# A change to a kernel

A Trainium2 kernel in raw Bass. Each change is traced through the code before it is run; then its result is given, and at the end why.

## The inputs

From the reference program:

~~~python
D_MODEL = 1024
BATCH = 1
SEQ = 256
DEPTH = 1
ATT_Q_HEADS = 8
ATT_KV_HEADS = 2
ATT_HEAD_DIM = 64
WINDOW = 128
ATT_BLOCK = 128
GLA_HEADS = 4
GLA_DK = 64
GLA_DV = 128
GLA_GATE_RANK = 16
GLA_GATE_NORMALIZER = 16.0
GLA_CHUNK = 64
N_EXPERTS = 32
TOP_K = 4
D_EXPERT = 1024
SWIGLU_LIMIT = 7.0
SWIGLU_ALPHA = 1.702
MOE_BLOCK = 128
NORM_EPS = 1e-6
ATT_WIDTH = ATT_Q_HEADS * ATT_HEAD_DIM
ATT_KV_WIDTH = ATT_KV_HEADS * ATT_HEAD_DIM
GLA_K_WIDTH = GLA_HEADS * GLA_DK
GLA_V_WIDTH = GLA_HEADS * GLA_DV
MIX_WIDTH = ATT_WIDTH + GLA_V_WIDTH
IN_SPLITS = (ATT_WIDTH, ATT_KV_WIDTH, ATT_KV_WIDTH, GLA_K_WIDTH, GLA_K_WIDTH, GLA_V_WIDTH, GLA_V_WIDTH, GLA_GATE_RANK)
IN_WIDTH = 2 * ATT_WIDTH + 2 * ATT_KV_WIDTH + 2 * GLA_K_WIDTH + 2 * GLA_V_WIDTH + GLA_GATE_RANK - ATT_WIDTH
HEAD_DIM = 64
NSA_HEADS = 4
NSA_W = NSA_HEADS * HEAD_DIM
NSA_CMP_LEN = 32
NSA_CMP_STRIDE = 16
NSA_CMP_HIDDEN = 256
NSA_SEL_BLOCK = 64
NSA_TOPN = 16
NSA_WINDOW = 512
MOBA_HEADS = 4
BIG = 1e9
def setup_inputs(seed=0):
    out = dict(first_inputs(seed))
    for name, value in second_inputs(seed + 1).items():
        if name != "x":
            out[name + "_2"] = value
    for name, value in third_inputs(seed + 2).items():
        if name != "x":
            out[name + "_3"] = value
    return out
def setup_inputs(seed=0):
    import zlib
    import numpy as np
    out = dict(_drawn_inputs(seed))
    spreads = {}
    factors = {'g_post_mix': 2.821,
     'g_post_ffn': 5.619,
     'sinks': 3.042,
     'b_mlp1': 4.62,
     'b_mlp2': 5.574,
     'c_3': 8.0,
     'w_ada_3': 8.0,
     'b_ada_3': 8.0,
     'norm1_3': 8.0,
     'norm2_3': 8.0,
     'w_in_3': 8.0,
     'w_ret_o_3': 8.0,
     'q_norm_3': 8.0,
     'kv_norm_3': 8.0,
     'w_uq_3': 8.0,
     'w_ukv_3': 8.0,
     'w_mla_o_3': 8.0,
     'w_out_3': 8.0,
     'w_grp_3': 8.0,
     'b_grp_3': 64.0,
     'w_exp_3': 8.0,
     'b_exp_3': 64.0,
     'w1_3': 8.0,
     'w3_3': 8.0,
     'w2_3': 8.0,
     'final_norm_3': 7.933}
    for name, (base, spread) in spreads.items():
        noise = np.random.default_rng([zlib.crc32(name.encode()), seed]).standard_normal(out[name].shape)
        drawn = base * np.exp(spread * noise) if base else spread * noise
        out[name] = __import__('jax').numpy.asarray(drawn.astype(out[name].dtype))
    for name, factor in factors.items():
        out[name] = (out[name] * factor).astype(out[name].dtype)
    return out
~~~

## The kernel

This version passes the check below. Parts that the changes do not touch are left out, as marked.

~~~python
from contextlib import ExitStack
import numpy as np
import concourse.bass as bass
from concourse import mybir
F32 = mybir.dt.float32
ALU = mybir.AluOpType
ACT = mybir.ActivationFunctionType
AX = mybir.AxisListType
P = 128
S = 256
NT = S // P
D = 1024
KT = D // P
# ... lines 14 to 20 left out
SLOTS = 3
SLAB = 4096
BANK = 512
# ... lines 24 to 40 left out
WORK_COLUMNS = QUAD_OF + PASSES3 + 2
NIOTA = 96
BLK, PART = 16, 4
# ... lines 44 to 56 stand in the diff
    first, end, first_slab, release, product, slab = {}, {}, {}, [], 0, 0
    for name, per_slab, extra in STAGES:
        first[name], first_slab[name] = product, slab
# ... lines 60 to 64 left out
        end[name] = product
    return first, end, first_slab, release
# ... lines 67 to 105 left out
def landed_plan():
    at, out = [0] * SLOTS, []
    for name, per_slab, _ in STAGES:
# ... lines 109 to 112 left out
def build(nc, I, out, rel_scratch):
    first, end, first_slab, release = product_plan()
    landed = landed_plan()
    with ExitStack() as ctx:
# ... lines 117 to 120 left out
        ring = sb("ring", [P, SLOTS, SLAB])
        X = sb("X", [P, NT, D])
        H = sb("H", [P, NT, D])
        HTY = sb("HTY", [P, SLAB])
        HT = HTY[:, 0:KT * S].rearrange("p (k s) -> p k s", k=KT)
        Y = HTY[:, KT * S:].rearrange("p (a d) -> p a d", a=NT)
        MOD = sb("MOD", [P, 6, D])
# ... lines 128 to 143 left out
        wr1 = sb("wr1", [P, KT, E1])
        wr3 = sb("wr3", [P, KT, G3 + E3])
# ... lines 146 to 166 left out
        cvec = shaped(cols[:, 0:16], (2, KT))
# ... lines 168 to 171 left out
        csil = shaped(cols[:, 64:80], (2, KT))
        var, std, rstd = stat[:, 64:80], stat[:, 80:96], stat[:, 96:112]
        moment = stat[:, 0:64]
        bnst = stat[:, 128:140]
        att_stat = [{n: stat[:, 144 + 32 * b + 4 * i:148 + 32 * b + 4 * i]
                     for i, n in enumerate(("max", "shift", "sum", "inv", "sink"))} for b in range(2)]
# ... lines 178 to 180 left out
        product_ready, product_free = sem("product_ready"), sem("product_free")
# ... lines 182 to 192 left out
        mix_ready, h2_ready, route_shift, route_exp, gates_ready = (sem(n) for n in (
            "mix_ready", "h2_ready", "route_shift", "route_exp", "gates_ready"))
# ... lines 195 to 197 left out
        m1_turn, m1_turn_read = ([sem(f"m1_{n}{b}") for b in range(2)] for n in ("turn", "turn_read"))
# ... lines 199 to 201 left out
        m3 = {n: sem("m3_" + n) for n in (
            "counted", "listed", "masked", "pick", "pick_back", "gather", "gather_read", "up", "sil", "hidden", "turn",
# ... lines 204 to 207 left out
        y2_ready, relu_ready, x2_ready, u1_ready, cq_ready, rope_ready = (sem(n) for n in (
            "y2_ready", "relu_ready", "x2_ready", "u1_ready", "cq_ready", "rope_ready"))
        ret_scores, ret_decayed, ret_out, ret_copied, ret_ready, mlarope_ready = (sem(n) for n in (
            "ret_scores", "ret_decayed", "ret_out", "ret_copied", "ret_ready", "mlarope_ready"))
        ret_gated, merge_ready, u2_ready, final_ready, mla_ready, convsilu_ready = (sem(n) for n in (
            "ret_gated", "merge_ready", "u2_ready", "final_ready", "mla_ready", "convsilu_ready"))
        att = {n: sem("att_" + n) for n in (
            "scores", "scores_read", "shift", "probs", "turned", "turned_copied", "out", "out_read", "sink")}
        lin = {n: sem("lin_" + n) for n in (
            "cum", "qdiff", "qexp", "queries", "kexp", "keys", "keys_used", "ddiff", "dexp", "sub", "diag", "diag_used", "tiles",
# ... lines 218 to 227 left out
        XG, XS, GPT = carve(512, KT, C1), carve(1024, BANK), carve(1536, S)
# ... lines 229 to 240 left out
        m1_slabs = [shaped(ring[:, j, :], (2, 2 * F1)) for j in range(3)] + [
            MOD[:, 1:5, :].rearrange("p (k m) d -> p k (m d)", k=2), shaped(HTY[:, :], (4, D)), carve(9216, 4, D)]
# ... lines 243 to 246 left out
        flat_h = H.rearrange("p a d -> p (a d)")
# ... lines 248 to 274 left out
        MG1, MG2 = carve(0, NT, D), MOD[:, 0:2, :]
        QNT, QPE, KNT, VV = carve(0, 8, S), carve(2048, 2, 4, S), carve(4096, 8, S), carve(9472, NT, D)
        YM = carve(0, NT, D)
# ... lines 278 to 309 left out
        def bias_of(u, pair):
            kind, t, grp, nk, _ = units[u]
# ... lines 312 to 319 left out
        def values_of(u, kt, h):
            kind, _, grp, _, _ = units[u]
# ... lines 322 to 339 left out
        def slot(s, k, n, off=0):
            return shaped(ring[:, s % SLOTS, off:off + k * n], (k, n))
        n_first, n_consts = 4, 27
        @block.sync
        def _(sp):
# ... lines 345 to 351 left out
            def load(s, dst, src):
                sp.dma_start(dst, src).then_inc(slab_landed[s % SLOTS], 16)
            def column_slabs(w, bounds, view=kpn):
                for lo, hi in zip(bounds, bounds[1:]):
                    s = slab()
                    load(s, slot(s, KT, hi - lo), view(w[:, lo:hi]))
            with nc.allow_non_contiguous_dma("short vectors"):
                for dst, src in ((cvec[:, 0, :], I["c"][0].rearrange("(p k) -> p k", k=KT)),
                                 (cvec[:, 1, :], I["c_3"][0].rearrange("(p k) -> p k", k=KT)),
                                 (ada_bias[0], I["b_ada"][0].rearrange("(n c) -> n c", c=P)), (ident[:, :], I["c_ident"])):
                    sp.dma_start(dst, src).then_inc(first_landed, 16)
            sp.dma_start(X[:, :, :], I["x"][0].rearrange("(a p) n -> p a n", p=P)).then_inc(x_landed, 16)
            def ada_view(ap):
                return ap.rearrange("(p k) n -> p k n", k=KT)
            wide = list(range(0, 6 * D + 1, BANK))
            column_slabs(I["w_ada"][0], wide[:5], ada_view)
            column_slabs(I["w_in"][0], [0, 512, 1024, 1536, 2048, 2320])
            column_slabs(I["w_ada"][0], wide[4:], ada_view)
# ... lines 370 to 375 left out
            sp.wait_ge(product_ready, end["out1"])
            for j in range(3):
                expert_slab(0, j)
            sp.wait_ge(h2_ready, NT)
# ... lines 380 to 393 left out
            for kv in range(2):
                s = slab()
                load(s, slot(s, 16, S), kpn(I["nsa_cmp_w1_2"][0, kv]))
            column_slabs(I["w_ada_3"][0], wide, ada_view)
            column_slabs(I["w_out_2"][0], [0, 512, 1024])
            column_slabs(I["w_ff1_2"][0], list(range(0, FF2 + 1, BANK)))
            for n in range(8):
                s = slab()
                load(s, slot(s, 32, P), kpn(I["w_ff2_2"][0][:, P * n:P * (n + 1)]))
# ... lines 403 to 405 left out
            load(s, slot(s, KT, 320), kpn(w3[:, 4480:4800]))
            for half in range(2):
                load(s, slot(s, KT, 64, 2560)[:, :, 32 * half:32 * half + 32],
# ... lines 409 to 411 left out
            for grp in range(2):
                s = slab()
                load(s, slot(s, 3, 768), kpn(I["w_uq_3"][0][:, 768 * grp:768 * (grp + 1)]))
                pe_cols = kpn(I["w_uq_3"][0]).rearrange("p k (h c) -> p k h c", h=8)
                for half in range(2):
                    dst = shaped(ring[:, s % SLOTS, 2304:3072], (3, 4, 64))[:, :, :, 32 * half:32 * half + 32]
                    c = P + 32 * (1 - half)
                    for k in range(3):
                        load(s, dst[:, k], pe_cols[:, k, 4 * grp:4 * grp + 4, c:c + 32])
            s = slab()
            load(s, slot(s, 2, 2048), kpn(I["w_ukv_3"][0]))
# ... lines 423 to 436 left out
            sp.wait_ge(product_ready, end["out3"])
            for j in range(3):
                expert_slab(0, j)
            sp.wait_ge(u2_ready, NT)
# ... lines 441 to 454 left out
            sp.dma_start(out[0].rearrange("(a p) n -> p a n", p=P), H[:, :, :]).then_inc(stored, 16)
            sp.wait_ge(stored, 16)
        @block.gpsimd
        def _(pool):
            n = [0]
            def const(dst, src):
                n[0] += 1
                pool.dma_start(dst, src).then_inc(consts_landed, 16)
            def row(ap):
                return ap.partition_broadcast(P)
            def vector(v):
                if v >= GVSLOTS:
                    pool.wait_ge(vec_used, v - GVSLOTS + 1)
                name = VECTORS[v]
                src = I[name] if name == "final_norm_3" else I[name][0]
                pool.dma_start(GV[:, v % GVSLOTS, :], row(src)).then_inc(vec_landed[v % GVSLOTS], 16)
            with nc.allow_non_contiguous_dma("short vectors"):
# ... lines 472 to 521 left out
            pool.wait_ge(h2_ready, NT)
# ... lines 523 to 525 left out
            pool.wait_ge(product_ready, end["route1"])
# ... lines 527 to 548 left out
        def _(pe):
# ... lines 550 to 557 left out
            def weights(s):
                pe.wait_ge(slab_landed[s % SLOTS], landed[s])
            def mm_k(o, lhs, rhs, nk, begin=True, end=True):
                for k in range(nk):
                    mm = pe.matmul(o, lhs(k), rhs(k), start=begin and k == 0, stop=end and k == nk - 1)
                return mm
            def turn(src, ready=None):
                for a in range(NT):
                    if ready is not None:
                        pe.wait_ge(ready, a + 1)
                    for half in range(2):
                        b = bank()
                        for k in range(4):
                            mm = pe.transpose(b[:, P * k:P * (k + 1)], src[:, a, P * (4 * half + k):P * (4 * half + k + 1)],
                                              ident[:, :])
                        close(mm)
            def tokens(rhs, width, lhs=HT, nk=KT, tiles=range(NT)):
                if width * NT <= BANK:
                    b = bank()
                    for a in range(NT):
                        mm = mm_k(b[:, a * width:(a + 1) * width], lambda k: lhs[:, k, P * a:P * (a + 1)], rhs, nk)
                    close(mm)
                else:
                    for a in range(NT):
                        b = bank()
                        close(mm_k(b[:, 0:width], lambda k: lhs[:, k, P * a:P * (a + 1)], rhs, nk))
            def features(cols_of, rhs=HT, nk=KT, m=P):
                b = bank()
                for i, c in enumerate(cols_of):
                    if isinstance(c, tuple):
# ... lines 588 to 596 left out
            def wide_stage(name, lhs=HT, width=BANK):
                n_slabs = next(len(per_slab) for stage, per_slab, _ in STAGES if stage == name)
                for i in range(n_slabs):
                    s = first_slab[name] + i
# ... lines 601 to 606 stand in the diff
                weights(s)
                w = slot(s, KT, BANK)
                b = bank()
                for k in range(KT):
# ... lines 611 to 624 left out
            def queries_of(u, pair):
                kind, t, grp, _, _ = units[u]
# ... lines 627 to 630 left out
            def keys_of(u, pair):
                kind, t, grp, nk, _ = units[u]
# ... lines 633 to 635 left out
            def scores(u):
                kind, t, grp, nk, _ = units[u]
# ... lines 638 to 721 left out
            turn(H, h1_ready)
            pe.wait_ge(product_free, end["h1T"])
            s = first_slab["in1"]
            weights(s)
            w = slot(s, KT, BANK)
            features([col(w, 0), col(w, P)])
            features([col(w, 2 * P), col(w, 3 * P)])
            weights(s + 1)
            w = slot(s + 1, KT, BANK)
            features([twice(w, 0), twice(w, 64)])
            tokens(lambda k: w[:, k, P:2 * P], P)
            features([col(w, S), col(w, S + P)])
            weights(s + 2)
            w2 = slot(s + 2, KT, BANK)
            features([col(w2, 0), col(w2, P)])
            tokens(lambda k: w2[:, k, S:2 * S], S)
            weights(s + 3)
            w3 = slot(s + 3, KT, BANK)
            tokens(lambda k: w3[:, k, 0:S], S)
            tokens(lambda k: w3[:, k, S:2 * S], S)
            weights(s + 4)
            w4 = slot(s + 4, KT, 272)
            tokens(lambda k: w4[:, k, 0:S], S)
# ... lines 745 to 756 left out
            def rest_of_modulation(i):
                for x in range(2):
                    modulation("ada1b", 0, 4 + 2 * i + x)
            attention(0, n_window, rest_of_modulation)
            linear_attention(0, GLA_KD, GLA_LD, GLA_AT, GVV, P)
# ... lines 762 to 768 stand in the diff
            pe.wait_ge(m1["masked"], 1)
            b = bank()
            for a in range(NT):
# ... lines 772 to 790 left out
            def gather(n):
# ... lines 792 to 794 left out
                for a in range(NT):
                    for half in range(2):
                        mm = pe.matmul(ps[C1 * half:C1 * (half + 1), 3, :], PICK[:, a, :], H[:, a, BANK * half:BANK * (half + 1)],
# ... lines 798 to 871 left out
            pe.sem_inc(m1["scatter"], 1)
            pe.wait_ge(product_free, end["rank1"])
# ... lines 874 to 892 left out
            turn(X)
# ... lines 894 to 898 left out
            s = first_slab["in2"]
            weights(s)
            w = slot(s, KT, BANK)
# ... lines 902 to 904 left out
            tokens(lambda k: w[:, k, 448:512], 64)
            weights(s + 1)
            w1 = slot(s + 1, KT, 396)
            features([twice(w1, 0)])
            tokens(lambda k: w1[:, k, 64:140], 76)
            features([col(w1, 140), col(w1, 268)])
            for i in range(4):
                weights(s + 2 + i)
                wi = slot(s + 2 + i, KT, BANK)
# ... lines 914 to 917 left out
                if i == 3:
                    tokens(lambda k: wi[:, k, 0:S], S)
                if i in (0, 3):
                    tokens(lambda k: wi[:, k, S:2 * S], S)
            pe.wait_ge(blocks_ready, 1)
            for kv in range(2):
                s = first_slab["cmp2"] + kv
                weights(s)
                w = slot(s, 16, S)
# ... lines 927 to 963 left out
            pe.wait_ge(product_free, end["convback"])
            tokens(lambda k: pww[:, k, :], S, lhs=CSIL, nk=2)
            linear_attention(1, HG_KD, HG_LD, HG_AT, IH, 64)
# ... lines 967 to 975 stand in the diff
                weights(s)
                w = slot(s, KT, BANK)
# ... lines 978 to 980 left out
            for i in range(8):
                s = first_slab["ff2"] + i
                weights(s)
                w = slot(s, 32, P)
                tokens(lambda k: w[:, k, :], P, lhs=FFT, nk=32)
            turn(H, u1_ready)
            pe.wait_ge(product_free, end["u1T"])
            s = first_slab["in3"]
            for i in range(9):
                weights(s + i)
                w = slot(s + i, KT, BANK if i < 8 else 384)
# ... lines 992 to 994 left out
                else:
                    tokens(lambda k: w[:, k, :], BANK if i < 8 else 384)
            weights(s + 9)
            w = slot(s + 9, KT, 320)
            wx = slot(s + 9, KT, 64, 2560)
            tokens(lambda k: w[:, k, 0:S], S)
# ... lines 1001 to 1022 left out
            wide_stage("gates3")
            pe.wait_ge(ret_ready, 1)
            turn(Y)
            pe.wait_ge(product_free, end["retT"])
            wide_stage("reto")
# ... lines 1028 to 1039 left out
            for grp in range(2):
                s = first_slab["uq"] + grp
                weights(s)
                w = slot(s, 3, 768).rearrange("p k (h c) -> p k h c", h=4)
# ... lines 1044 to 1048 left out
            s = first_slab["ukv"]
            weights(s)
            w = slot(s, 2, 2048).rearrange("p k (h c) -> p k h c", h=8)
            for j in range(4):
                features([lambda k, h=2 * j + i: w[:, k, h, 0:P] for i in range(2)], rhs=CKVT, nk=2)
            for half in range(2):
                tokens(lambda k: w[:, k, 4 * half:4 * half + 4, P:], BANK, lhs=CKVT, nk=2)
            pe.wait_ge(mlarope_ready, 1)
            pe.wait_ge(product_free, end["ukv"])
            attention(n_window + n_nsa, len(units))
# ... lines 1059 to 1069 stand in the diff
            pe.wait_ge(product_free, end["route3"])
            for a in range(NT):
                for half in range(2):
# ... lines 1073 to 1082 left out
            def gather(n):
# ... lines 1084 to 1086 left out
                for half in range(2):
                    for k in range(4):
                        mm = mm_k(ps[:, 2 + half, P * k:P * (k + 1)], lambda a: H[:, a, 4 * half + k:D:KT],
                                  lambda a: PICK3[:, a, :], NT)
                    mm.then_inc(m3["gather"], 1)
            def up(n, q):
# ... lines 1093 to 1095 left out
                for k in range(KT):
                    for t in range(JOBS):
                        mm = pe.matmul(ps[32 * t:32 * (t + 1), 0, :].rearrange("p (x f) -> p x f", x=2),
                                       XG3[:, k, C3 * t:C3 * (t + 1)], m3_slabs[t][:, :, k, :], start=k == 0, stop=k == KT - 1)
# ... lines 1100 to 1109 left out
            def turn_hidden(n):
# ... lines 1111 to 1113 left out
                mm.then_inc(m3["turn"], 1)
# ... lines 1115 to 1131 left out
            def quad_pass(n, q, first=False):
                up(n, q)
                if not first:
# ... lines 1135 to 1140 left out
            quad_pass(0, 0, first=True)
# ... lines 1142 to 1147 left out
        def _(act):
# ... lines 1149 to 1151 left out
            def step(ins):
                ins.then_inc(act_step, 1)
                steps[0] += 1
                act.wait_ge(act_step, steps[0])
            def product():
                g = done[0]
                act.wait_ge(product_ready, g + 1)
                done[0] += 1
                return ps[:, g % PBANKS, :]
            def read(dst, src, func=ACT.Copy, **kw):
                act.activation(dst, src, func, **kw).then_inc(product_free, 1)
            def two(b, n=S):
                return b[:, 0:2 * n].rearrange("p (c n) -> p c n", c=2)
            def root(n):
                roots[0] += 1
                act.wait_ge(var_ready, roots[0])
                act.activation(std[:, 0:n], var[:, 0:n], ACT.Sqrt).then_inc(std_ready, 1)
            def turned():
                for a in range(NT):
                    for half in range(2):
                        b = product()
                        read(HT[:, 4 * half:4 * half + 4, P * a:P * (a + 1)], b.rearrange("p (k n) -> p k n", k=4))
            def wide(dst, func=ACT.Copy):
                for i in range(2):
# ... lines 1176 to 1181 stand in the diff
                read(BD[64:P, first_slot:first_slot + n, 1, :], v[64:P])
            def modulation(j, i):
                read(ada_quarters[j], product()[:, 0:P])
                read(MOD.rearrange("p m d -> p (m d)")[:, BANK * i:BANK * (i + 1)], product())
            def attention(u0, u1, between=lambda i: None):
                for u in range(u0, u1):
                    kind, t, grp, nk, _ = units[u]
                    st = att_stat[u % 2]
                    act.wait_ge(att["shift"], u + 1)
# ... lines 1191 to 1194 left out
                    for h in range(4):
                        ins = act.activation(sP[:, h, 0:nk], sS[:, h, 0:nk], ACT.Exp, bias=st["shift"][:, h:h + 1],
# ... lines 1197 to 1216 left out
            def linear_attention(n, cum, KDb, dst, dv):
                act.wait_ge(lin["queries"], n + 1)
                for i in range(1, NBLK):
                    if i >= 2:
                        act.wait_ge(lin["keys_used"], NBLK * n + i - 1)
                    for pair in range(2):
                        ins = act.activation(KDb[:, i % 2, pair, 0:BLK * i], cum[:, pair, 0:BLK * i], ACT.Exp,
                                             bias=cum[:, pair, BLK * i - 1:BLK * i], scale=-1.0)
                    ins.then_inc(lin["kexp"], 1)
                act.wait_ge(lin["out"], n + 1)
                for a in range(NT):
                    act.activation(dst[:, a, :], ps[:, 4 + a, 0:4 * dv], ACT.Copy).then_inc(lin["read"], 1)
            def log_sigmoid_part(dst, src):
                step(act.activation(dst, src, ACT.Abs))
                step(act.activation(dst, dst, ACT.Exp, scale=-1.0))
                act.activation(dst, dst, ACT.Ln, bias=1.0).then_inc(loglog_ready, 1)
            act.wait_ge(first_landed, 16 * n_first)
            act.activation(csil[:, :, :], cvec[:, :, :], ACT.Silu).then_inc(cond_ready, 1)
            root(2)
# ... lines 1236 to 1248 left out
            read(GQ[:, :, :], two(product()), scale=0.125)
# ... lines 1250 to 1267 left out
                    within_blocks(0, GLA_LD)
            attention(0, n_window, rest_of_modulation)
            queries_decay(0, LQ[:, :, :, :])
# ... lines 1271 to 1279 stand in the diff
            act.activation(LX[:, :, :], LX[:, :, :], ACT.Exp).then_inc(route_exp, 1)
            read(MASKED[:, :], product()[:, 0:3 * E1])
            def slots(n):
# ... lines 1283 to 1293 left out
            def gate(n):
                act.wait_ge(m1["glu"], n + 1)
                act.activation(sig, glu, ACT.Sigmoid, scale=1.702).then_inc(m1["sig"], 1)
# ... lines 1297 to 1303 left out
            def expert_pass(n):
# ... lines 1305 to 1309 left out
                gate(n)
# ... lines 1311 to 1313 left out
            gate(0)
# ... lines 1315 to 1330 left out
            root(2)
# ... lines 1332 to 1354 left out
            act.activation(FH[:, :, :], FH[:, :, :], ACT.Sigmoid, scale=-1.0).then_inc(keep_ready, 1)
# ... lines 1356 to 1371 left out
            root(2)
            act.wait_ge(convln_ready, 1)
            act.activation(CTOK[:, :, :], CTOK[:, :, :], ACT.Silu).then_inc(convsilu_ready, 1)
            read(CSIL[:, :, :], two(product()))
            read(Y[:, :, 512:768], two(product()))
# ... lines 1377 to 1391 stand in the diff
            for i in range(4):
                read(RK[:, 2 * i:2 * i + 2, :], two(product()))
            wide(RV)
            wide(RG, ACT.Silu)
# ... lines 1396 to 1399 left out
            root(4)
# ... lines 1401 to 1403 left out
            root(8)
            wide(MG1, ACT.Sigmoid)
            wide(MG2, ACT.Sigmoid)
            turned()
            wide(H)
# ... lines 1409 to 1417 left out
            for j in range(4):
                read(KNT[:, 2 * j:2 * j + 2, :], two(product()))
# ... lines 1420 to 1429 stand in the diff
            act.activation(LE[:, :, :], LE[:, :, :], ACT.Exp).then_inc(route_exp, 1)
            read(MASKED3[:, :], product()[:, 0:3 * E3])
# ... lines 1432 to 1436 left out
            def gate(n):
                act.wait_ge(m3["up"], n + 1)
                act.activation(sil3, ps[:, 0, 0:F3], ACT.Silu).then_inc(m3["sil"], 1)
            def turned_hidden(n):
                act.wait_ge(m3["turn"], n + 1)
# ... lines 1442 to 1448 left out
            def quad_pass(n):
                gate(n)
# ... lines 1451 to 1464 left out
            root(2)
        @block.vector
        def _(dve):
            steps = [0]
            roots = [0]
            vectors = [0]
            def step(ins):
                ins.then_inc(dve_step, 1)
                steps[0] += 1
                dve.wait_ge(dve_step, steps[0])
# ... lines 1475 to 1482 stand in the diff
                vectors[0] += 1
                tell(ins, vec_used, vectors[0])
            def moments(src, i):
                n = src.shape[-1]
                parts = -(-n // BANK)
# ... lines 1488 to 1495 stand in the diff
                    variance = var[:, 0:n]
# ... lines 1497 to 1503 stand in the diff
                m = MOD[:, scale, :]
# ... lines 1505 to 1510 stand in the diff
                inverse_roots(NT, 1e-6, square=True)
                before()
                for a in range(NT):
                    step(dve.scalar_tensor_tensor(H[:, a, :], src[:, a, :], rstd[:, a:a + 1], MOD[:, scale, :], ALU.mult, ALU.mult))
                    tell(dve.tensor_tensor(H[:, a, :], H[:, a, :], MOD[:, shift, :], ALU.add), ready, a + 1)
            def add_gated_norm(src, gate, semaphore, value):
                for a in range(NT):
                    dve.wait_ge(semaphore, value - (NT - 1 - a))
                    moments(src[:, a, :], a)
                inverse_roots(NT, 1e-6, square=True)
                for a in range(NT):
                    step(dve.scalar_tensor_tensor(src[:, a, :], src[:, a, :], rstd[:, a:a + 1], MOD[:, gate, :], ALU.mult, ALU.mult))
                    step(dve.tensor_tensor(X[:, a, :], X[:, a, :], src[:, a, :], ALU.add))
            def add_gated(src, gate):
                step(dve.tensor_tensor(src[:, :, :], src[:, :, :], both(MOD[:, gate, :]), ALU.mult))
# ... lines 1526 to 1545 stand in the diff
                st = att_stat[u % 2]
                dve.wait_ge(att["scores"], u + 1)
                if u >= 1:
# ... lines 1549 to 1556 left out
                step(dve.tensor_reduce(st["max"], sS[:, :, 0:nk], AX.X, ALU.max))
                if kind == "window":
                    sink = sinks[:, 4 * grp:4 * grp + 4]
                    step(dve.tensor_tensor(st["max"], st["max"], sink, ALU.max))
                    step(dve.tensor_tensor(st["sink"], sink, st["max"], ALU.subtract))
                tell(dve.tensor_scalar(st["shift"], st["max"], FLOOR, -1.0, ALU.max, ALU.mult), att["shift"], u + 1)
            def finish(u):
# ... lines 1564 to 1570 left out
                step(dve.reciprocal(st["inv"], st["sum"]))
# ... lines 1572 to 1577 left out
                dst = Y[:, t, at:at + 4 * width].rearrange("p (h d) -> p h d", h=4)
                add = kind in ("sel", "win")
                tell(dve.tensor_tensor(ONSA if add else dst, o, st["inv"].unsqueeze(2).to_broadcast([P, 4, width]), ALU.mult),
                     att["out_read"], u + 1)
                if add:
                    step(dve.tensor_tensor(dst, dst, ONSA, ALU.add))
            def attention(u0, u1, between=lambda i: None):
                shift(u0)
                for u in range(u0, u1):
                    if u + 1 < u1:
                        shift(u + 1)
                    between(u - u0)
                    finish(u)
            def within_blocks(n, q, k, cum, LDb):
# ... lines 1592 to 1601 left out
                def parts_before():
                    for pair in range(2):
                        v = c5[:, pair].rearrange("p b t j -> p t b j")
                        step(dve.tensor_tensor(LQS[:, pair], v[:, 1:], v[:, 0:NPART - 1, :, PART - 1:].to_broadcast([P, 3, NBLK, PART]),
                                               ALU.subtract))
                    step(dve.memset(KS, 0.0))
                    for b in range(1, NPART):
                        step(dve.tensor_tensor(before_part[b - 1], c4[:, :, :, PART * b - 1:PART * b].to_broadcast([P, 2, NBLK, PART * b]),
                                               c4[:, :, :, 0:PART * b], ALU.subtract))
                def within_part():
                    for pair in range(2):
                        step(dve.tensor_tensor(ld4[pair], later(cum, pair), earlier(cum, pair).rearrange("p i (g s) -> p i g s", s=PART),
                                               ALU.subtract))
# ... lines 1615 to 1633 left out
            def queries_decay(n, cum, LQb):
                c4 = cum.rearrange("p c (b i) -> p c b i", i=BLK)
                step(dve.tensor_copy(LQb[:, :, 0, :], c4[:, :, 0, :]))
                for pair in range(2):
                    ins = dve.tensor_tensor(LQb[:, pair, 1:, :], c4[:, pair, 1:, :],
                                            c4[:, pair, 0:NBLK - 1, BLK - 1:BLK].to_broadcast([P, NBLK - 1, BLK]), ALU.subtract)
# ... lines 1640 to 1642 left out
            def linear_attention(n, q, k, LQb, KDb, AT):
# ... lines 1644 to 1656 left out
                dve.sem_inc(lin["keys"], 1)
# ... lines 1658 to 1680 left out
            def log_sigmoid_sums(n, z, part, cum, factor):
                dve.wait_ge(loglog_ready, n)
                for c in range(2):
                    ins = dve.scalar_tensor_tensor(part[:, c, :], z[:, c, :], 0.0, part[:, c, :], ALU.min, ALU.subtract)
# ... lines 1685 to 1691 left out
            def head_rms(o, width, n0=0):
                for a in range(NT):
                    for h in range(4):
                        moments(o[:, a, width * h:width * (h + 1)], 4 * a + h)
                inverse_roots(8, 1e-6, square=True)
# ... lines 1697 to 1700 left out
            rms_modulate(X, 0, 1, h1_ready, first_scale)
# ... lines 1702 to 1711 left out
            for a in range(NT):
                for h in range(4):
                    oh = o[:, a, P * h:P * (h + 1)]
                    step(dve.scalar_tensor_tensor(oh, oh, rstd[:, 4 * a + h:4 * a + h + 1], gla_norm, ALU.mult, ALU.mult))
            tell(dve.tensor_tensor(o, o, GG[:, :, :], ALU.mult), mix_ready, 1)
# ... lines 1717 to 1724 stand in the diff
            for a in range(NT):
                step(dve.max(TOPL[:, a, :], LOGITS1[:, a, :]))
                step(dve.match_replace(CHOSEN1[:, a, :], TOPL[:, a, :], LOGITS1[:, a, :], -1.0e30))
            tell(dve.tensor_tensor(MASK[:, :, :], CHOSEN1[:, :, 4:], LOGITS1[:, :, 4:], ALU.not_equal), m1["masked"], 1)
            tell(dve.tensor_tensor(LX[:, :, :], LOGITS1[:, :, 4:], TOPL[:, :, 4:5].to_broadcast([P, NT, E1]), ALU.subtract), route_shift, 1)
# ... lines 1730 to 1733 left out
            def pick(e, offset, n, astep):
                astep(dve.tensor_copy(gcur.unsqueeze(2), GT[:, :, bass.ds(e, 1)]))
                astep(dve.tensor_scalar(rcur.unsqueeze(2), EPLACE[:, :, bass.ds(e, 1)], offset, None, ALU.subtract))
# ... lines 1737 to 1742 left out
            dve.wait_ge(product_free, end["rank1"])
# ... lines 1744 to 1753 left out
            step(dve.tensor_reduce(EPASS, EMORE, AX.X, ALU.add))
# ... lines 1755 to 1762 left out
            step(dve.tensor_reduce(WORK[:, OF_PASS:], PASSED1, AX.X, ALU.add))
# ... lines 1764 to 1767 left out
            step(dve.tensor_reduce(moment[:, 0:NT], GT[:, :, :], AX.X, ALU.add))
            step(dve.reciprocal(moment[:, 2:2 + NT], moment[:, 0:NT]))
            tell(dve.tensor_tensor(GT[:, :, :], GT[:, :, :], moment[:, 2:2 + NT].unsqueeze(2).to_broadcast([P, NT, E1]),
# ... lines 1771 to 1780 left out
            step(dve.tensor_reduce(START1, PASSED1, AX.X, ALU.max))
            step(dve.tensor_tensor(OFFSET1, number, START1, ALU.subtract))
# ... lines 1783 to 1804 left out
            add_gated_norm(Y, 5, m1["sum_read"], NT)
            dve.sem_inc(x1_ready, 1)
# ... lines 1807 to 1841 left out
            for a in range(NT):
                moments(CTOK[:, a, :], a)
            inverse_roots(NT, 1e-5)
# ... lines 1845 to 1855 left out
            for a in range(NT):
                oa = o[:, a, :].rearrange("p (h d) -> p h d", h=4)
# ... lines 1858 to 1873 stand in the diff
                x1, x2 = r[:, 0:8:2, :], r[:, 1:8:2, :]
                cos, sin = (ropes[:, i, :].unsqueeze(1).to_broadcast([P, 4, S]) for i in range(2))
# ... lines 1876 to 1879 left out
                step(dve.tensor_tensor(x1, x1, RTMP[:, 1], ALU.subtract))
# ... lines 1881 to 1888 left out
            for a in range(NT):
                moments(CQ[:, a, :], 2 * a)
                moments(CKV[:, a, :], 2 * a + 1)
            inverse_roots(4, 1e-6, square=True)
            for a in range(NT):
                step(dve.scalar_tensor_tensor(CQ[:, a, :], CQ[:, a, :], rstd[:, 2 * a:2 * a + 1], qn_row, ALU.mult, ALU.mult))
                ins = dve.scalar_tensor_tensor(CKV[:, a, :], CKV[:, a, :], rstd[:, 2 * a + 1:2 * a + 2], kvn_row, ALU.mult, ALU.mult)
# ... lines 1896 to 1904 left out
            for a in range(NT):
                for h in range(4):
                    moments(Y[:, a, S * h:S * (h + 1)], 4 * a + h)
            inverse_roots(8, 1e-6)
# ... lines 1909 to 1914 left out
            tell(dve.tensor_tensor(H[:, :, :], H[:, :, :], MG1[:, :, :], ALU.mult), ret_gated, 1)
            dve.wait_ge(product_free, end["uq"])
            for j in range(2):
                step(dve.tensor_tensor(QPE[:, j, :, :], QPE[:, j, :, :],
                                       ropes[:, 2 + j, :].unsqueeze(1).to_broadcast([P, 4, S]), ALU.mult))
# ... lines 1920 to 1932 stand in the diff
            step(dve.tensor_tensor(LOGITS3[:, :, 7:43], LR[:, :, :], both(b_route3), ALU.add))
            for a in range(NT):
# ... lines 1935 to 1937 left out
            step(dve.tensor_scalar(GPEN, GSEL, 1.0, -NEG, ALU.subtract, ALU.mult))
# ... lines 1939 to 1948 left out
            step(dve.tensor_tensor(LE[:, :, 0:G3], LOGITS3[:, :, 7:7 + G3], TOPG[:, :, 7:8].to_broadcast([P, NT, G3]), ALU.subtract))
            tell(dve.tensor_tensor(LE[:, :, G3:], INGROUP[:, :, 0:E3], TOPE[:, :, 6:7].to_broadcast([P, NT, E3]), ALU.subtract),
# ... lines 1951 to 1957 left out
            def pick(first_expert, offset, n, astep):
                astep(dve.tensor_copy(gcur3, GE[:, :, bass.ds(first_expert, JOBS)]))
                astep(dve.tensor_scalar(rcur3, EPLACE3[:, :, bass.ds(first_expert, JOBS)], offset, None, ALU.subtract))
# ... lines 1961 to 1974 left out
            step(dve.tensor_reduce(QCOUNT, count.rearrange("p (q t) -> p q t", t=JOBS), AX.X, ALU.max))
# ... lines 1976 to 1978 left out
            step(dve.tensor_reduce(QCOUNT, QMORE, AX.X, ALU.add))
# ... lines 1980 to 1987 left out
            step(dve.tensor_reduce(WORK3[:, 1 + QUADS:], PASSED, AX.X, ALU.add))
# ... lines 1989 to 1991 left out
            step(dve.tensor_reduce(START3, PASSED, AX.X, ALU.max))
            step(dve.tensor_tensor(OFFSET3, number, START3, ALU.subtract))
            step(dve.tensor_scalar(OFFSET3, OFFSET3, float(C3), None, ALU.mult))
            dve.wait_ge(route_exp, 2)
            GSUM = moment[:, 0:8]
            step(dve.tensor_tensor(GE, LE[:, :, G3:], MASK3, ALU.mult))
            step(dve.tensor_reduce(GSUM[:, 0:NT], LE[:, :, 0:G3], AX.X, ALU.add))
            step(dve.tensor_reduce(GSUM[:, NT:2 * NT], GE, AX.X, ALU.add))
            step(dve.tensor_tensor(GSUM[:, 2 * NT:3 * NT], GSUM[:, 0:NT], GSUM[:, NT:2 * NT], ALU.mult))
            step(dve.reciprocal(GSUM[:, 3 * NT:4 * NT], GSUM[:, 2 * NT:3 * NT]))
# ... lines 2002 to 2027 left out
            add_gated(Y, 5)
            for a in range(NT):
                moments(X[:, a, :], a)
            inverse_roots(NT, 1e-6, square=True)
            g = vector()
            for a in range(NT):
                ins = dve.scalar_tensor_tensor(H[:, a, :], X[:, a, :], rstd[:, a:a + 1], g, ALU.mult, ALU.mult)
# ... lines 2035 to 2037 left out
            dve.sem_inc(final_ready, 1)
# ... lines 2039 to 2053 left out
~~~

## The check

Each version is built for the chip and then run in the instruction-level simulator with its race detector on. The run must end, and the outputs must be finite and agree with the reference within bounds. A version can fail by a data race, a semaphore race, a deadlock, NaN or inf, wrong values, a read of memory that it has not written, or a refusal by the build. The simulator fills memory that was never written with NaN and refuses most reads of bytes that still belong to an earlier tile.

## Change 1, to the kernel above

~~~diff
--- before.py
+++ after.py
@@ -44,13 +44,13 @@
 NBLK, NPART = S // BLK, BLK // PART
 STAGES = [
     ("ada1a", [2] * 4, 0), ("rel", [], 1), ("h1T", [], 4), ("in1", [2, 3, 2, 2, 2], 0), ("gate1", [], 1), ("flip", [], 5),
-    ("ada1b", [2] * 8, 0), ("mix1T", [], 4), ("out1", [2, 2], 0), ("h2T", [], 4), ("route1", [], 1), ("rank1", [], 1),
+    ("ada1b", [2] * 8, 0), ("mix1T", [], 4), ("out1", [3, 1], 0), ("h2T", [], 4), ("route1", [], 1), ("rank1", [], 1),
     ("x1T", [], 4), ("convw", [], 1), ("in2", [4, 3, 2, 2, 2, 2], 0), ("cmp2", [1, 1], 3), ("ada3", [2] * 12, 0), ("convT", [], 1),
-    ("convback", [], 1), ("pw2", [], 1), ("mix2T", [], 4), ("out2", [2, 2], 0), ("y2T", [], 4), ("ff1", [2] * 8, 0),
+    ("convback", [], 1), ("pw2", [], 1), ("mix2T", [], 4), ("out2", [3, 1], 0), ("y2T", [], 4), ("ff1", [2] * 8, 0),
     ("ff2", [1] * 8, 0),
     ("u1T", [], 4), ("in3", [2] * 10, 0), ("gates3", [2] * 4, 0),
     ("retT", [], 4), ("reto", [2, 2], 0), ("cqT", [], 3), ("uq", [4, 4], 0), ("ukv", [8], 0),
-    ("mlaT", [], 4), ("mlao", [2, 2], 0), ("mergeT", [], 4), ("out3", [2, 2], 0),
+    ("mlaT", [], 4), ("mlao", [3, 1], 0), ("mergeT", [], 4), ("out3", [3, 1], 0),
     ("u2T", [], 4), ("route3", [], 1), ("rank3", [], 1),
 ]
 def product_plan():
@@ -601,6 +601,14 @@
                     weights(s)
                     w = slot(s, KT, BANK)
                     tokens(lambda k: w[:, k, :], BANK, lhs)
+            def wide_by_tile(name, lhs=HT):
+                s = first_slab[name]
+                weights(s)
+                weights(s + 1)
+                for a in range(NT):
+                    for i in range(2):
+                        w = slot(s + i, KT, BANK)
+                        tokens(lambda k: w[:, k, :], BANK, lhs, tiles=(a,))
             def modulation(name, j, i):
                 at = i - (4 if name == "ada1b" else 0)
                 s = first_slab[name] + at
@@ -762,7 +770,7 @@
             pe.wait_ge(mix_ready, 1)
             turn(Y)
             pe.wait_ge(product_free, end["mix1T"])
-            wide_stage("out1")
+            wide_by_tile("out1")
             turn(H, h2_ready)
             pe.wait_ge(product_free, end["h2T"])
             tokens(lambda k: wr1[:, k, :], E1)
@@ -967,9 +975,8 @@
             pe.wait_ge(mix_ready, 2)
             turn(Y)
             pe.wait_ge(product_free, end["mix2T"])
-            wide_stage("out2")
-            pe.wait_ge(y2_ready, 1)
-            turn(X)
+            wide_by_tile("out2")
+            turn(X, y2_ready)
             pe.wait_ge(product_free, end["y2T"])
             for i in range(8):
                 s = first_slab["ff1"] + i
@@ -1059,11 +1066,10 @@
             pe.wait_ge(mla_ready, 1)
             turn(Y)
             pe.wait_ge(product_free, end["mlaT"])
-            wide_stage("mlao")
-            pe.wait_ge(merge_ready, 1)
-            turn(H)
+            wide_by_tile("mlao")
+            turn(H, merge_ready)
             pe.wait_ge(product_free, end["mergeT"])
-            wide_stage("out3")
+            wide_by_tile("out3")
             turn(H, u2_ready)
             pe.wait_ge(product_free, end["u2T"])
             tokens(lambda k: wr3[:, k, :], G3 + E3)
@@ -1176,6 +1182,13 @@
                     for a in range(NT):
                         b = product()
                         read(dst[:, a, BANK * i:BANK * (i + 1)], b, func)
+            def wide_by_tile(dst, roots_of_tile):
+                for a in range(NT):
+                    for i in range(2):
+                        b = product()
+                        read(dst[:, a, BANK * i:BANK * (i + 1)], b)
+                    for _ in range(roots_of_tile):
+                        root(1)
             def diagonal(b, first_slot, n):
                 v = b[:, 0:S * n].rearrange("p (c n) -> p c n", c=n)
                 act.activation(BD[0:64, first_slot:first_slot + n, 0, :], v[0:64], ACT.Copy)
@@ -1271,9 +1284,7 @@
             linear_attention(0, CUM, GLA_KD, Y[:, :, BANK:], P)
             root(8)
             turned()
-            wide(H)
-            root(2)
-            root(2)
+            wide_by_tile(H, 2)
             turned()
             read(LOGITS1[:, :, 4:], two(product(), E1))
             act.wait_ge(route_shift, 1)
@@ -1377,15 +1388,15 @@
             linear_attention(1, HCUM, HG_KD, Y[:, :, 768:], 64)
             root(8)
             turned()
-            wide(H)
-            root(2)
+            wide_by_tile(H, 1)
             turned()
             for i in range(16):
                 read(FFT[:, 2 * i:2 * i + 2, :], two(product()), ACT.Relu)
             for i in range(8):
                 read(H[:, :, P * i:P * (i + 1)], two(product(), P))
-            root(2)
-            root(2)
+            for a in range(NT):
+                root(1)
+                root(1)
             turned()
             for i in range(4):
                 read(RQ[:, 2 * i:2 * i + 2, :], two(product()))
@@ -1420,10 +1431,9 @@
             wide(VV)
             attention(n_window + n_nsa, len(units))
             turned()
-            wide(YM)
+            wide_by_tile(YM, 0)
             turned()
-            wide(H)
-            root(2)
+            wide_by_tile(H, 1)
             turned()
             read(LR[:, :, :], two(product(), G3 + E3))
             act.wait_ge(route_shift, 2)
@@ -1475,8 +1485,8 @@
             def tell(ins, signal, value):
                 ins.then_inc(signal, 1)
                 dve.wait_ge(signal, value)
-            def vector():
-                v = vectors[0]
+            def vector(ahead=0):
+                v = vectors[0] + ahead
                 dve.wait_ge(vec_landed[v % GVSLOTS], 16 * (v // GVSLOTS + 1))
                 return GV[:, v % GVSLOTS, :]
             def vector_done(ins):
@@ -1488,8 +1498,8 @@
                 for c in range(parts):
                     step(dve.bn_stats(bnst[:, 6 * c:6 * c + 6], src[:, BANK * c:min(n, BANK * (c + 1))]))
                 step(dve.bn_aggr(moment[:, 2 * i:2 * i + 2], bnst[:, 0:6 * parts]))
-            def inverse_roots(n, eps, square=False):
-                mean, variance = moment[:, 0:2 * n:2], moment[:, 1:2 * n:2]
+            def inverse_roots(n, eps, square=False, first=0):
+                mean, variance = (moment[:, 2 * first + i:2 * (first + n):2] for i in range(2))
                 if square:
                     step(dve.tensor_tensor(var[:, 0:n], mean, mean, ALU.mult))
                     step(dve.tensor_tensor(var[:, 0:n], var[:, 0:n], variance, ALU.add))
@@ -1497,7 +1507,7 @@
                 roots[0] += 1
                 tell(dve.tensor_scalar(var[:, 0:n], variance, eps, None, ALU.add), var_ready, roots[0])
                 dve.wait_ge(std_ready, roots[0])
-                step(dve.reciprocal(rstd[:, 0:n], std[:, 0:n]))
+                step(dve.reciprocal(rstd[:, first:first + n], std[:, 0:n]))
             def both(v):
                 return v.unsqueeze(1).to_broadcast([P, NT, v.shape[-1]])
             def gain_scale(scale):
@@ -1505,6 +1515,19 @@
                 vector_done(dve.scalar_tensor_tensor(m, m, 1.0, vector(), ALU.add, ALU.mult))
             def gain_gate(gate):
                 vector_done(dve.tensor_tensor(MOD[:, gate, :], MOD[:, gate, :], vector(), ALU.mult))
+            def rms_modulate_tile(src, shift, scale, ready, a):
+                moments(src[:, a, :], a)
+                inverse_roots(1, 1e-6, square=True, first=a)
+                step(dve.scalar_tensor_tensor(H[:, a, :], src[:, a, :], rstd[:, a:a + 1], MOD[:, scale, :], ALU.mult, ALU.mult))
+                tell(dve.tensor_tensor(H[:, a, :], H[:, a, :], MOD[:, shift, :], ALU.add), ready, a + 1)
+            def add_gated_norm_tile(src, gate, a):
+                moments(src[:, a, :], a)
+                inverse_roots(1, 1e-6, square=True, first=a)
+                step(dve.scalar_tensor_tensor(src[:, a, :], src[:, a, :], rstd[:, a:a + 1], MOD[:, gate, :], ALU.mult, ALU.mult))
+                step(dve.tensor_tensor(X[:, a, :], X[:, a, :], src[:, a, :], ALU.add))
+            def add_gated_tile(src, gate, a):
+                step(dve.tensor_tensor(src[:, a, :], src[:, a, :], MOD[:, gate, :], ALU.mult))
+                step(dve.tensor_tensor(X[:, a, :], X[:, a, :], src[:, a, :], ALU.add))
             def rms_modulate(src, shift, scale, ready, before=lambda: None):
                 for a in range(NT):
                     moments(src[:, a, :], a)
@@ -1526,20 +1549,18 @@
                 step(dve.tensor_tensor(X[:, :, :], X[:, :, :], src[:, :, :], ALU.add))
             def center_scale(dst, src, i):
                 step(dve.tensor_scalar(dst, src, moment[:, 2 * i:2 * i + 1], rstd[:, i:i + 1], ALU.subtract, ALU.mult))
-            def add_layer_norm(src, ready):
+            def add_layer_norm(src, ready, after=lambda a: None):
                 for a in range(NT):
                     dve.wait_ge(product_free, ready[a])
                     step(dve.scalar_tensor_tensor(X[:, a, :], X[:, a, :], 2.0 ** 0.25, src[:, a, :], ALU.mult, ALU.add))
                     moments(X[:, a, :], a)
-                inverse_roots(NT, 1e-5)
-                g = vector()
-                for a in range(NT):
-                    ins = dve.scalar_tensor_tensor(X[:, a, :], X[:, a, :], moment[:, 2 * a:2 * a + 1], g, ALU.subtract, ALU.mult)
+                    inverse_roots(1, 1e-5, first=a)
+                    gain, shift = vector(), vector(1)
+                    ins = dve.scalar_tensor_tensor(X[:, a, :], X[:, a, :], moment[:, 2 * a:2 * a + 1], gain, ALU.subtract, ALU.mult)
                     step(ins) if a == 0 else vector_done(ins)
-                g = vector()
-                for a in range(NT):
-                    ins = dve.scalar_tensor_tensor(X[:, a, :], X[:, a, :], rstd[:, a:a + 1], g, ALU.mult, ALU.add)
+                    ins = dve.scalar_tensor_tensor(X[:, a, :], X[:, a, :], rstd[:, a:a + 1], shift, ALU.mult, ALU.add)
                     step(ins) if a == 0 else vector_done(ins)
+                    after(a)
             scale_of = {"window": 0.125, "cmp": 0.125, "sel": 0.125, "win": 0.125, "moba": 0.125, "mla": 192.0 ** -0.5}
             def shift(u):
                 kind, t, grp, nk, _ = units[u]
@@ -1717,8 +1738,10 @@
             dve.wait_ge(product_free, end["ada1b"])
             gain_gate(2)
             gain_scale(4)
-            add_gated_norm(H, 2, product_free, end["out1"])
-            rms_modulate(X, 3, 4, h2_ready)
+            for a in range(NT):
+                dve.wait_ge(product_free, end["out1"] - 2 * (NT - 1 - a))
+                add_gated_norm_tile(H, 2, a)
+                rms_modulate_tile(X, 3, 4, h2_ready, a)
             step(dve.memset(LOGITS1[:, :, 0:4], 1.0e30))
             dve.wait_ge(product_free, end["route1"])
             step(dve.tensor_tensor(LOGITS1[:, :, 4:], LOGITS1[:, :, 4:], both(b_router), ALU.add))
@@ -1858,16 +1881,14 @@
                 step(dve.tensor_tensor(oa, oa, rstd[:, 4 * a:4 * a + 4].unsqueeze(2).to_broadcast([P, 4, 64]), ALU.mult))
             step(dve.tensor_tensor(o, o, both(hgrn_g), ALU.mult))
             tell(dve.tensor_tensor(o, o, GH[:, :, :], ALU.mult), mix_ready, 2)
-            add_layer_norm(H, (end["out2"] - 1, end["out2"]))
-            dve.sem_inc(y2_ready, 1)
+            add_layer_norm(H, (end["out2"] - 2, end["out2"]), lambda a: dve.sem_inc(y2_ready, 1))
             for i in range(16):
                 dve.wait_ge(product_free, end["y2T"] + i + 1)
                 f = FFT[:, 2 * i:2 * i + 2, :]
                 dve.tensor_tensor(f, f, f, ALU.mult).then_inc(relu_ready, 1)
             dve.wait_ge(product_free, end["ada3"])
             gain_scale(1)
-            add_layer_norm(H, (end["ff2"], end["ff2"]))
-            rms_modulate(X, 0, 1, u1_ready)
+            add_layer_norm(H, (end["ff2"], end["ff2"]), lambda a: rms_modulate_tile(X, 0, 1, u1_ready, a))
             dve.wait_ge(tables_landed, 32)
             for i, r in enumerate((RQ, RK)):
                 dve.wait_ge(product_free, end["u1T"] + 4 * (i + 1))
@@ -1920,13 +1941,15 @@
             tell(dve.tensor_tensor(QPE[:, 0, :, :], QPE[:, 0, :, :], QPE[:, 1, :, :], ALU.add), mlarope_ready, 1)
             attention(n_window + n_nsa, len(units))
             dve.sem_inc(mla_ready, 1)
-            dve.wait_ge(product_free, end["mlao"])
-            step(dve.tensor_tensor(YM[:, :, :], YM[:, :, :], MG2[:, :, :], ALU.mult))
-            tell(dve.tensor_tensor(H[:, :, :], H[:, :, :], YM[:, :, :], ALU.add), merge_ready, 1)
+            for a in range(NT):
+                dve.wait_ge(product_free, end["mlao"] - 2 * (NT - 1 - a))
+                step(dve.tensor_tensor(YM[:, a, :], YM[:, a, :], MG2[:, a, :], ALU.mult))
+                tell(dve.tensor_tensor(H[:, a, :], H[:, a, :], YM[:, a, :], ALU.add), merge_ready, a + 1)
             gain_scale(4)
-            dve.wait_ge(product_free, end["out3"])
-            add_gated(H, 2)
-            rms_modulate(X, 3, 4, u2_ready)
+            for a in range(NT):
+                dve.wait_ge(product_free, end["out3"] - 2 * (NT - 1 - a))
+                add_gated_tile(H, 2, a)
+                rms_modulate_tile(X, 3, 4, u2_ready, a)
             step(dve.memset(LOGITS3, 1.0e30))
             step(dve.memset(INGROUP, 1.0e30))
             dve.wait_ge(product_free, end["route3"])
~~~

### Trace

1. The hunks in order.
   - STAGES: out1, out2, mlao and out3 go from [2, 2] to [3, 1]. reto keeps [2, 2].
   - PE gains `wide_by_tile`: it waits for both slabs, then runs a outer and i inner.
   - PE call sites: out1, out2, mlao and out3 use it. `turn(X, y2_ready)` and `turn(H, merge_ready)` now wait 1, then 2.
   - ACT gains `wide_by_tile(dst, roots_of_tile)`, called with 2 roots (out1), 1 (out2), 0 (YM), 1 (out3). After ff2 there are four `root(1)`.
   - DVE: `vector(ahead)`, `inverse_roots(first)`, three per-tile helpers and a rewritten `add_layer_norm`.
   - DVE call sites: out1, out2, mlao and out3, with waits at end-2 and end, and ff2, where both tiles wait for end.

2. Does [3, 1] match the real use of the slabs? PE issues (a0,i0) from slab s, (a0,i1) from s+1, (a1,i0) from s, (a1,i1) from s+1. The last read of slab s is product 3 and the last read of s+1 is product 4. The sums stay 4, so every `first` and `end` is unchanged. Had the list stayed [2, 2], slab s would have been released one product early; it did not. The body of `product_plan` is partly left out, but each list in STAGES is a per-slab product count.

3. Can `weights(s + 1)` before any product block for ever? With SLOTS = 3, the load of s+1 reuses the slot of s-2, whose products precede this stage. The load of s+3 into slot s needs product 3, which comes after both waits. The number of loads per slab is unaltered, so `landed[s]` is too.

4. PE products. `tokens` with width 512 has 512*2 > 512, so it takes the else branch, where `tiles=(a,)` gives one bank and one close per call. There are four closes. ACT reads dst[:,0,0:512], dst[:,0,512:1024], dst[:,1,0:512], dst[:,1,512:1024]: the same order as PE. The lambda over `w` is consumed inside the call, before `w` changes. lhs is HT, as the replaced calls had by default.

5. Do the roots pair up? Every count must match in number, order and width.
   - out1: DVE per tile does `add_gated_norm_tile` (one) and `rms_modulate_tile` (one); ACT does 2 per tile after two reads. Both sides give 4, all width 1.
   - out2: `add_layer_norm` has one per tile, and its callback is only a `sem_inc`. ACT has 1 per tile.
   - ff2: norm root, then the callback's modulate root, per tile; ACT has `root(1)` twice for each a.
   - mlao: none on either side.
   - out3: `add_gated_tile` has none and modulate has one; ACT has 1.
   The totals 4, 2, 4, 0, 2 agree.

6. Can ACT stuck in a root stop DVE? In out1, ACT finishes reads 1 and 2, so product_free = end-2. DVE waits for `end["out1"] - 2*(2-1-0)` = end-2, computes var and raises var_ready. ACT answers both roots. ACT then reads products 3 and 4, product_free = end, and DVE goes on with a=1. Nothing in that chain up to ACT's answer to both roots needs PE beyond products 1 and 2. PE may meanwhile sit in `turn(H, h2_ready)` at value 1, with products 3 and 4 already issued or waiting only for banks that ACT's earlier reads free. In mlao and out3 the waits are again end-2 and end.

7. var and std both use column 0 on consecutive roots. DVE overwrites var only after `wait_ge(std_ready, roots)` and the stepped reciprocal. ACT overwrites std only after the next var_ready, which DVE raises after that reciprocal completes. Both directions are ordered by semaphores.

8. Slices of `inverse_roots`. For first=1, n=1: mean is moment[:,2:4:2], which is column 2; variance is moment[:,3:4:2], column 3. `moments(..., 1)` writes columns 2 to 3. rstd goes to column 1 and is read as rstd[:,1:2]. For n=8, first=0, the slices are 0:16:2 and 1:16:2, as before. All the columns read are written first.

9. `add_layer_norm` vectors, starting with vectors[0] = v. At a=0, gain is v and shift is v+1, and both instructions step without counting. At a=1 the same two APs are formed before any count; the gain's `vector_done` gives v+1, the shift's gives v+2. Does waiting for v+1 while vec_used is v hang? Pool loads v+1 once vec_used >= v+2-GVSLOTS, which holds for GVSLOTS >= 2. The value of GVSLOTS is in left-out lines; the modulo indexing and the per-slot semaphores fit a ring of several slots. With one slot this would hang, but no printed line gives that. Neither callback calls `vector()`, so the order of VECTORS holds.

10. The values of the norm: centre times gain uses moment[:,2a] before the callback rewrites it, then rstd[:,a] times that plus shift. At ff2 the callback rewrites moment and rstd column a only after both uses, and overwrites H[:,a] only after its add into X. H[:,1] is untouched until its own turn.

11. Buffers under the new overlap. While ACT writes H[:,1,:] in out1, DVE modifies H[:,0,:] and PE transposes H[:,0,:] after h2_ready 1: disjoint bytes. PE transposing X[:,0,:] in y2T runs beside DVE writes to X[:,1,:]: disjoint too. Each `sem_inc(y2_ready)` follows an instruction whose completion DVE has waited for (`step` or `tell`), so an increment by the sequencer is sound here.

12. HT: could y2T or h2T copies overwrite it while PE still reads it for tile 1? ACT's `turned` starts from a product that PE closes after all four wide products. The Trainium skill's TensorE page says matmuls complete in program order, so those reads are over.

13. mlao to out3. Does ACT overwrite H before PE has transposed it? ACT writes H[:,0] for out3 only on an out3 product, later on PE than the mergeT transposes and their waits for merge_ready 1 and 2. YM lies over QNT at carve(0); the mla attention's matmuls precede mlao on PE, so ACT's writes come after them.

14. Other waiters. SP and Pool wait `h2_ready, NT`, and SP waits `u2_ready, NT`; those still mean both tiles. SP's MOD[:,1:5] load then follows every read of MOD entries 2, 3 and 4.

15. Forecast. The riskiest new access is DVE's work on tile 0 while ACT still fills tile 1, closed by the end-2 wait together with the changed product order. The lookahead vector is next, resting on a slot count not shown. No printed line leads to a fault, so a pass is expected.

Verdict before the run: it passes the check (chance of passing: 88 in 100).

### Result

The version failed with a data race.

~~~text
RaceCondition: Single-core race (core 0)
WRITE(ring) without proper synchronization with prior op READ(ring) which is PE instruction #889, but this WRITE is only synchronized with PE instructions through #880. The current op is SDMA packets on HWDGE queue of SP (qSPDynamicHW) engines 0,1,2,3,4,5,6,7,8,9,10,11,12,13,14,15 (#26 on engine 0).
Prior Instruction I-1509 :  PE Matmult wait:S[product_free]>=53 out=[dt.float32@ps_set+512:[[4096, 128], [1, 512]]] in=[dt.float32@ring_set+8192:[[12288, 128], [1, 512]], dt.float32@HTY_set+128:[[4096, 128], [1, 128]]] start_tensor_calc=True stop_tensor_calc=False tile_size=(128, 128) tile_position=(0, 0) 
Current Instruction I-95 :  SP DMACopy out=[dt.float32@ring_set+8192:[[12288, 128], [1, 4096]]] in=[dt.float32@in_w_mlp1_set+1048576:[[4096, 128], [1, 4096]]] queue=qSPDynamicHW mode=Copy oob_is_err=True cce_op=AluOpType.bypass single_packet=False ant_dge_precooked=True  update:S[m1_landed2]+=16
~~~

## Trying a fix

The message sets SP's load of `w_mlp1` into ring slot 2 (`m1_landed2`) against PE matmul #889, still reading that slot. SP is ordered only through PE #880. `wide_by_tile` passes `tiles=(a,)`, but the wide branch of `tokens` loops over `range(NT)` and ignores it, so each call closes two products: eight in `out1`, not four. STAGES gives `end["mix1T"]` 50 and `end["out1"]` 54, so SP's wait passes after two calls. The third call re-reads slab 17, in slot 17 % 3 = 2; #889, on tile 1 (HTY+128), opens its second product. Step 4 assumed one close per call. The loop must honour `tiles`; mending it in `tokens` cures all four call sites. The narrow branch packs both tiles into one product, and no printed call gives it `tiles`.

~~~diff
--- before.py
+++ after.py
@@ -579,5 +579,5 @@
                     close(mm)
                 else:
-                    for a in range(NT):
+                    for a in tiles:
                         b = bank()
                         close(mm_k(b[:, 0:width], lambda k: lhs[:, k, P * a:P * (a + 1)], rhs, nk))
~~~

Each call now closes one product, so `out1`, `out2`, `mlao` and `out3` close four each, in the order in which ACT reads them, and 54 again means that `out1` is finished. Calls without `tiles` keep both tiles. The remaining risk is what the early race hid: the lookahead in `vector`, which needs at least two vector slots, and the per-tile roots. Their counts and orders agree in the printed lines, so a pass is likely. Chance of passing: 88 in 100.

The patched version passed the check.

The run confirms that each call must close one product, and the result passed the check; it was not run on a chip. The patch cures the fault, adds no order and gives up no part of the change. The per-tile roots and the lookahead in `vector` passed with it, but no run tested them alone. The narrow branch of `tokens` still ignores `tiles`, harmlessly for the printed calls. The counts take one product for each `close` and sum STAGES in order; the bodies of `bank` and `close`, part of `product_plan` and the value of GVSLOTS stand in left-out lines, and the passing run agrees with that reading.

## Why change 1 failed

The deciding rule comes from the code and the message: a slot may be refilled only after its last read. Before the change `wide_stage` passed no `tiles`, and two closes per slab matched [2, 2]. A chip would be harmed too (not run): the DMA can replace weights still to be read, and ACT's second read would put a tile 1 result into `H[:, 0, 512:1024]`.

The trace in hindsight. Step 4 went wrong: "`tiles=(a,)` gives one bank and one close per call. There are four closes." The parameter's name was taken for its effect, though the printed body of `tokens` has `for a in range(NT):` in both branches.

Step 2's product numbers fall with it: slab s is last read at product 6 of the stage, slab s+1 at product 8. Step 3's answer about blocking holds: the plan's product 3 comes after both waits, though it does not mark the last read of slab s. Step 6 counts four products as well: in that version PE reaches `turn(H, h2_ready)` only after eight. Step 4's "the same order as PE" and step 12's "all four wide products" are also false. So is step 13's claim that ACT writes `H[:,0]` for out3 only on an out3 product, since ACT's reads lag behind PE's surplus products. Step 15 rests on that product order, and its "No printed line leads to a fault" is false: the loop in `tokens` is printed. Step 14 let SP's loads into MOD pass but never visited the `product_ready` wait at `end["out1"]` that guards the ring.

To carry over. When a change relies on an optional argument of an existing helper, check that the branch taken uses it, and recount the products each call closes against the plan that releases ring slots.
